# A change to a kernel

A Trainium2 kernel in Tile for eight cores. Each change is traced through the code before it is run; then its result is given, and at the end why.

## The inputs

From the reference program:

~~~python
D_MODEL = 2048
BATCH = 1
SEQ = 512
DEPTH = 1
CHUNK = 64
CONV_WIDTH = D_MODEL
CONV_K = 3
SSM_WIDTH = D_MODEL // 2
SSM_GROUP = 16
SSM_GROUPS = SSM_WIDTH // SSM_GROUP
SSM_STATE = 64
DT_MIN = 0.001
DT_MAX = 0.1
RMS_EPS = 1e-6
_SIZES = (CONV_WIDTH, CONV_WIDTH, CONV_WIDTH, CONV_WIDTH,
          SSM_WIDTH, SSM_WIDTH,
          D_MODEL, D_MODEL)
N_IN = int(sum(_SIZES))
SPLITS = tuple(int(s) for s in np.cumsum(_SIZES)[:-1])
D_MIX = D_MODEL
WIDTH_A = D_MIX // 2
WIDTH_B = D_MIX - WIDTH_A
CHUNK_2 = 128
HEADS_A = 8
DH_A = WIDTH_A // HEADS_A
HEADS_B = 16
DH_B = WIDTH_B // HEADS_B
Q_BLOCK = 128
EPS = 1e-6
SPLIT_SIZES = (WIDTH_A, WIDTH_A, WIDTH_A, WIDTH_B, WIDTH_B, WIDTH_B, WIDTH_B, HEADS_B)
D_IN = sum(SPLIT_SIZES)
_drawn_inputs = setup_float32
def setup_float32(seed=0):
    out = dict(first_inputs(seed))
    for name, value in second_inputs(seed + 1).items():
        if name != "x":
            out[name + "_2"] = value
    return out
def setup_float32(seed=0):
    import zlib
    import numpy as np
    out = dict(_drawn_inputs(seed))
    spreads = {}
    factors = {'norm_g': 5.152,
     'a_re': 64.0,
     'a_im': 64.0,
     'log_dt': 64.0,
     'b_re': 64.0,
     'b_im': 64.0,
     'c_re': 64.0,
     'c_im': 64.0,
     'b_glu': 200.0,
     'b_ada_2': 4.881,
     'ln_v_b_2': 8.0,
     'd_skip': 3.435,
     'w_glu': 4.84,
     'w_out_b': 2.993}
    for name, (base, spread) in spreads.items():
        noise = np.random.default_rng([zlib.crc32(name.encode()), seed]).standard_normal(out[name].shape)
        drawn = base * np.exp(spread * noise) if base else spread * noise
        out[name] = __import__('jax').numpy.asarray(drawn.astype(out[name].dtype))
    for name, factor in factors.items():
        out[name] = (out[name] * factor).astype(out[name].dtype)
    return out
def setup_inputs():
    return {k: jnp.asarray(v).astype(jnp.bfloat16) for k, v in setup_float32(0).items()}
~~~

## The kernel

This version passes the check below. Parts that the changes do not touch are left out, as marked.

~~~python
import math
import numpy as np
import concourse.bass as bass
from concourse import mybir
_AX = ("core_a", "core_b", "hbm")
def input_shard_spec():
    col3 = (None, None, _AX)
    grp = (None, _AX, None)
    return {
        "x": col3, "norm_g": (None, _AX),
        "conv_w": col3, "w_out_a": col3, "w_glu": col3, "w_out_b": col3, "w_o": col3, "w_out_2": col3,
        "a_re": grp, "a_im": grp, "log_dt": (None, _AX),
        "b_re": (None, _AX, None, None), "b_im": (None, _AX, None, None),
        "c_re": (None, _AX, None, None), "c_im": (None, _AX, None, None),
        "d_skip": grp, "b_glu": (None, _AX), "final_g": (_AX,),
        "norm_g_2": (None, _AX), "ln_v_g_2": (None, _AX), "ln_v_b_2": (None, _AX),
        "w_s_2": (None, _AX, None, None), "b_s_2": (None, _AX, None), "b_f_2": (None, _AX),
        "final_g_2": (_AX,),
    }
def kernel(tc, ins, outs):
    nc = tc.nc
    BF, F32 = mybir.dt.bfloat16, mybir.dt.float32
    A = mybir.AluOpType
    ACT = mybir.ActivationFunctionType
    X = mybir.AxisListType.X
    V, S, G, T, SY = nc.vector, nc.scalar, nc.gpsimd, nc.tensor, nc.sync
    out = outs[0]
    GRP = [list(range(8))]
    D, EPS, TWO_PI = 2048, 1e-6, 6.283184
    MAGIC = 12582912.0
# ... lines 31 to 46 left out
    with es:
# ... lines 48 to 53 left out
        ET = mybir.EngineType
        es.enter_context(tc.manual_schedule(engines={ET.PE, ET.DVE, ET.Activation, ET.SP, ET.Pool}))
        def acc(shape, dt=F32):
            return pacc.tile(shape, dt, name="acc", tag="acc")
        def aux(shape, dt=F32):
            return paux.tile(shape, dt, name="aux", tag="aux")
        def sb(shape, dt, name, tag=None, bufs=None):
            kw = {}
            if bufs:
                kw["bufs"] = bufs
            return ap_.tile(shape, dt, name=name, tag=tag or name, **kw)
        def table(name):
            S.preload_act_table_set(name)
        xs = sb([128, 4, 256], BF, "xs", tag="xq")
        SY.dma_start(out=xs[:], in_=ins["x"][0].rearrange("(k p) n -> p k n", p=128))
        cb = cp.tile([128, 448], BF, name="cb")
        S.dma_start(out=cb[:, 0:128], in_=cb_d[:, 0:128])
        gcb = cp.tile([128, 2], BF, name="gcb")
        S.dma_start(out=gcb[:], in_=ins["norm_g"][0].rearrange("(b p) -> p b", p=128))
        pid = SY.partition_id()
        def slab(i):
            return wp.tile([128, 16, 258 if i == 5 else 256], BF, name="w", tag="w%d" % i)
        def wcol(src, off, n):
            return src[0, :, bass.ds(pid * n + off, n)].rearrange("(k p) n -> p k n", p=128)
        def wfull(src):
            return src[0].rearrange("(k p) n -> p k n", p=128)
# ... lines 80 to 85 left out
        prow2 = cp.tile([8, 128], BF, name="prow2")
        SY.dma_start(out=prow2[0:4, :], in_=ins["a_re"][0].rearrange("(q a) p -> q (a p)", a=2))
        SY.dma_start(out=prow2[4:8, :], in_=ins["a_im"][0].rearrange("(q a) p -> q (a p)", a=2))
        ldt = cp.tile([4, 2], BF, name="ldt")
        SY.dma_start(out=ldt[:], in_=ins["log_dt"][0].rearrange("(q a) -> q a", a=2))
        prow = cp.tile([64, 128], BF, name="prow")
# ... lines 92 to 99 left out
        cf = cp.tile([128, 580], F32, name="cf")
        epst = cp.tile([128, 2], F32, name="epst")
# ... lines 102 to 110 left out
        def warm(n):
            for _ in range(n):
                T.matmul(p_wz[:], lhsT=wz[:, 0:128], rhs=wz[:], start=True, stop=True)
# ... lines 114 to 118 left out
        gcol = cp.tile([128, 2], F32, name="gcol")
# ... lines 120 to 122 left out
        hT = gp_.tile([128, 8, 2, 512], BF, name="hT", tag="gA")
        sxg = gp_.tile([128, 8, 4], F32, name="sxg")
        shg = gp_.tile([128, 8, 2], F32, name="shg")
        ybg = gp_.tile([128, 8, 512], BF, name="ybg")
        yag = gp_.tile([128, 8, 2, 512], BF, name="yag", tag="gB")
        yb2g = gp_.tile([128, 8, 512], BF, name="yb2g")
        def bc(cc, i, dst, src, pat):
            cc.remote_dma_broadcast_einops(dst, src, remote_sem=cc.sems[i], repeat=pat)
            cc.wait_inc(cc.sems[i], 16, acquire=[dst])
# ... lines 132 to 148 left out
        bre = cp.tile([128, 4, 16], BF, name="bre")
        bim = cp.tile([128, 4, 16], BF, name="bim")
# ... lines 151 to 156 left out
        def gated_slab(i):
            t = slab(i)
            V.tensor_copy(t[0:1, 0, 0:1], hown[0:1, 1, 511:512])
            return t
# ... lines 161 to 171 left out
        cfb = cp.tile([128, 388], BF, name="cfb")
        SY.dma_start(out=cfb[:], in_=cf_d[:, :])
        cld = cp.tile([128, 2, 2, 64], BF, name="cld")
# ... lines 175 to 181 left out
        def load_ad(s):
            t = slab(0) if s == 2 else gated_slab((4, 6)[s])
            SY.dma_start(out=t[:, :, 0:256], in_=wcol(ins["w_ada_2"], 2048 * s, 256))
            w_ad.append(t)
# ... lines 186 to 194 left out
        bad_bc = cp.tile([128, 256], BF, name="bad_bc")
        SY.dma_start(out=bad_bc[:], in_=ins["b_ada_2"][0, bass.ds(pid * 256 + 4096, 256)].unsqueeze(0).partition_broadcast(128))
        fg_bc = cp.tile([128, 256], BF, name="fg_bc")
        SY.dma_start(out=fg_bc[:], in_=ins["final_g"][:].unsqueeze(0).partition_broadcast(128))
        fg2_bc = cp.tile([128, 256], BF, name="fg2_bc")
        SY.dma_start(out=fg2_bc[:], in_=ins["final_g_2"][:].unsqueeze(0).partition_broadcast(128))
        lnb_bc = cp.tile([128, 128], BF, name="lnb_bc")
        SY.dma_start(out=lnb_bc[:], in_=ins["ln_v_b_2"][:, :].partition_broadcast(128))
        bf_bc = cp.tile([128, 2], BF, name="bf_bc")
        SY.dma_start(out=bf_bc[:], in_=ins["b_f_2"][:, :].partition_broadcast(128))
        wsl = cp.tile([128, 128], BF, name="wsl")
        SY.dma_start(out=wsl[:], in_=ins["w_s_2"][0, 0])
        bsr = cp.tile([1, 128], BF, name="bsr")
# ... lines 208 to 224 left out
        def load_late(src, which):
# ... lines 226 to 238 left out
            else:
                late["w2"] = slab(4)
                V.tensor_copy(late["w2"][0:1, 0, 0:1], src)
                for q in range(2):
                    SY.dma_start(out=late["w2"][:, 8 * q:8 * q + 8, 0:256], in_=wfull(ins["w_out_2"])[:, 8 * q:8 * q + 8])
        def proj(w, coff):
            ps = acc([128, 512])
            for kt in range(16):
                T.matmul(ps[:], lhsT=w[:, kt, coff:coff + 128], rhs=hT[:, kt // 2, kt % 2, :], start=(kt == 0), stop=(kt == 15))
            return ps
        ps_v = [acc([128, 512]) for _ in range(2)]
        def v_piece(c, hh):
            o = slice(256 * hh, 256 * hh + 256)
            for b in range(2):
                for r in range(8):
                    T.matmul(ps_v[b][:, o], lhsT=w_v[:, 2 * r + c, 128 * b:128 * b + 128], rhs=hT[:, r, c, o],
                             start=(r + c + hh == 0), stop=(r + c == 8), skip_group_check=True)
# ... lines 256 to 260 left out
        ldrow = cp.tile([4, 2, 64], BF, name="ldrow")
        V.tensor_copy(ldrow[:], ldt[:].unsqueeze(2).to_broadcast([4, 2, 64]))
        pc = cp.tile([128, 8], F32, name="pc")
# ... lines 264 to 289 left out
        def turns(ap, scr):
            V.tensor_scalar(scr, ap, MAGIC, MAGIC, A.add, A.subtract)
            yield
            V.tensor_tensor(ap, ap, scr, A.subtract)
        def weave(*gens):
            gens = list(gens)
            while gens:
                for g in list(gens):
                    try:
                        next(g)
                    except StopIteration:
                        gens.remove(g)
# ... lines 302 to 322 left out
        def split2(dst, src):
            V.tensor_copy(dst[:, 0], src)
            V.tensor_tensor(dst[:, 1], src, dst[:, 0], A.subtract)
        def bcast_rows(ps, hl, n):
            for k in range(n):
                for w in range(2):
                    T.matmul(ps[:, 128 * k:128 * k + 128], lhsT=hl[:, w, k:k + 1].to_broadcast([128, 128]), rhs=identb,
                             start=(k + w == 0), stop=(w == 1), skip_group_check=True)
        def scales():
            V.tensor_copy(sxs[:, 0], sx[:])
            yield
            V.tensor_tensor(sxs[:, 1], sx[:], sxs[:, 0], A.subtract)
            yield
# ... lines 336 to 422 left out
        qc = cp.tile([128, 34], F32, name="qc")
# ... lines 424 to 433 left out
        def conv(b):
            V.scalar_tensor_tensor(cn[:, b], cv[:, b, 1:513], cwc(1, b), cn[:, b], A.mult, A.add)
            V.scalar_tensor_tensor(cn[:, b], cv[:, b, 2:514], cwc(2, b), cn[:, b], A.mult, A.add)
            G.tensor_tensor(cn[:, b], cn[:, b], rx[:], A.mult)
# ... lines 438 to 453 left out
        for ri in range(2):
# ... lines 455 to 459 left out
            else:
                S.copy(bt[:, ri], p_bt[:])
        ctb = sb([128, 2, 128], BF, "ctb")
        p_ct = aux([128, 2, 128], BF)
        for ri in range(2):
            T.transpose(p_ct[:, ri], cld[:, ri].rearrange("p a b -> p (a b)"), identb)
        V.tensor_copy(ctb[:, 0], p_ct[:, 0])
        V.tensor_scalar(ctb[:, 1], p_ct[:, 1], -1.0, None, A.mult)
        ps_z = proj(w_uz, 128)
        zth = sb([128, 512], BF, "zth", tag="sgz", bufs=2)
# ... lines 470 to 479 left out
        ctm = sb([128, 2, 128], F32, "ctm")
        G.tensor_tensor(ctm[:], ctb[:], glm.unsqueeze(1).to_broadcast([128, 2, 128]), A.mult)
        cow = sb([128, 2, 4, 16], F32, "cow")
        ctv = ctm[:].rearrange("p r (g a c) -> p r g a c", g=4, a=2)
# ... lines 484 to 507 left out
        for hh in range(2):
            p_k = aux([128, 4, 128])
            for t in range(4):
                for ri in range(2):
                    T.matmul(p_k[:, t], lhsT=bazf[:, 4 * hh + t, ri], rhs=ctb[:, ri], start=(ri == 0), stop=(ri == 1))
            S.copy(kl[:, 4 * hh:4 * hh + 4], p_k[:])
        G.tensor_scalar(dg0[:], identf, qc[:, 32:33], None, A.mult)
# ... lines 515 to 520 left out
        def ada_mv(s):
            for b in range(2):
                for kt in range(16):
                    T.matmul(p_m[:, 2 * s + b:2 * s + b + 1], lhsT=w_ad[s][:, kt, 128 * b:128 * b + 128], rhs=cndb[:, kt:kt + 1],
                             start=(kt == 0), stop=(kt == 15), skip_group_check=True)
# ... lines 526 to 546 left out
        def za(b):
            ps = proj(w_za, 128 * b)
            zt = sb([128, 512], BF, "zt", tag="sgz", bufs=2)
            zr = sb([128, 512], F32, "zr", tag=("zr1", "zr0")[b])
            V.tensor_tensor(zr[:], ps[:], rx[:], A.mult)
            S.activation(zt[:], zr[:], ACT.Tanh, scale=0.5)
            zp = sb([128, 512], BF, "zp", tag=("yb2", "sgl")[b])
            V.scalar_tensor_tensor(zp[:], zt[:], 1.0, zr[:], A.add, A.mult)
            V.tensor_tensor(ya[:, b], zp[:], cn[:, b], A.mult)
            bc(cc, 4 + b, yag[:, :, b], ya[:, b], "R p t -> S p R t")
# ... lines 557 to 576 left out
        def sgate(dst, w, b):
            ps = proj(w, 128 * b)
            zr = sb([128, 512], F32, "zr", tag=("zr1", "zr0")[b])
            V.tensor_tensor(zr[:], ps[:], rx[:], A.mult)
            S.activation(dst[:, b], zr[:], ACT.Tanh, scale=0.5)
# ... lines 582 to 606 left out
        mg = gp_.tile([128, 2, 2, 8, 256], BF, name="mg", tag="gA")
        h2g = gp_.tile([128, 2, 2, 8, 258], BF, name="h2g")
        stg = gp_.tile([128, 2, 8, 4], F32, name="stg")
# ... lines 610 to 636 left out
        FB = ((w_qk, 0), (w_qk, 128), (late["ug"], 0), (late["ug"], 128))
# ... lines 638 to 645 left out
        def shift_a():
            p_s = aux([128, 4])
            for i, o in enumerate((0, 130)):
                for kt in range(16):
                    T.matmul(p_s[:, i:i + 1], lhsT=w_nv[:, kt, o:o + 128], rhs=sht[:, kt:kt + 1], start=(kt == 0), stop=(kt == 15))
            for kt in range(16):
                T.matmul(p_s[:, 2:4], lhsT=sht[:, kt:kt + 1].to_broadcast([128, 128]), rhs=w_nv[:, kt, 128:130], start=(kt == 0), stop=(kt == 15))
            split2(shl, p_s[:, 0:2])
            V.tensor_tensor(shb[:, 128:130], p_s[:, 2:4], bf_bc[:], A.add)
        def shift_b():
            p_sh = aux([128, 256])
            bcast_rows(p_sh, shl, 2)
            S.copy(shb[:, 0:128], p_sh[:, 0:128])
            S.copy(shb[:, 130:258], p_sh[:, 128:256])
# ... lines 660 to 662 left out
        def w_o(h, b):
            tk = slice(256 * h, 256 * h + 256)
            ps = acc([128, 256])
            for k in range(2):
                for r in range(8):
                    T.matmul(ps[:], lhsT=w_wo[:, 2 * r + k, 128 * b:128 * b + 128], rhs=mg[:, h, k, r],
                             start=(r + k == 0), stop=(r + k == 8))
            V.scalar_tensor_tensor(x1[b][:, tk], ps[:], 0.5, xotf[:, b, tk], A.mult, A.add)
            V.tensor_scalar(h2o[:, h, b], x1[b][:, tk], coef[:, b:b + 1], None, A.mult)
            bc(cc, 4 + 2 * h + b, h2g[:, h, b, :, 0:256], h2o[:, h, b], "R p t -> S p R t")
            S.activation(sqs[h][:, 0, b], x1[b][:, tk], ACT.Square)
            S.activation(sqs[h][:, 1, b], x1[b][:, tk], ACT.Square, scale=qc[:, 16 + b:17 + b])
        def w_o_stats(h):
            p_st = aux([128, 4])
            for t in range(2):
                for q in range(2):
                    for b in range(2):
                        T.matmul(p_st[:, 2 * t + q:2 * t + q + 1], lhsT=sqs[h][:, q, b, 128 * t:128 * t + 128], rhs=onesb[:, 0:1],
                                 start=(b == 0), stop=(b == 1))
            sto = sb([128, 4], F32, "sto", bufs=2)
            V.tensor_copy(sto[:], p_st[:])
            bc(cc, 8 + h, stg[:, h], sto[:], "R p s -> S p R s")
# ... lines 685 to 687 left out
        FB = FB + ((late["g2"], 0),)
# ... lines 689 to 692 left out
        w_o(1, 1)
        load_late(h2o[0:1, 1, 1, 0:1], "w2")
        w_w2 = late["w2"]
        rs1 = sb([128, 2, 2, 2], F32, "rs1")
        rb = sb([128, 512], F32, "rb", tag="rx")
# ... lines 698 to 704 left out
        I32 = mybir.dt.int32
        def rsq(x, shape, E, n=3):
            y = sb(shape, F32, "rsy", bufs=2)
            u = sb(shape, F32, "rsu", bufs=2)
            E.tensor_scalar(y[:].bitcast(I32), x.bitcast(I32), -0.5, float(0x5F3759DF), A.mult, A.add)
            yield
            for it in range(n):
                E.tensor_tensor(u[:], y[:], y[:], A.mult)
                yield
                if E is V:
                    V.scalar_tensor_tensor(u[:], u[:], -0.5, x, A.mult, A.mult)
                    yield
                    V.scalar_tensor_tensor(x if it == n - 1 else y[:], u[:], 1.5, y[:], A.add, A.mult)
                    yield
                else:
                    E.tensor_tensor(u[:], u[:], x, A.mult)
                    E.tensor_scalar(u[:], u[:], -0.5, 1.5, A.mult, A.add)
                    E.tensor_tensor(x if it == n - 1 else y[:], u[:], y[:], A.mult)
        R1 = lambda tb: rs1[:, tb // 2, tb % 2, 0:1]
        RR = lambda tb: rs1[:, tb // 2, tb % 2, 1:2]
        dgs = {}
        def stats(h):
# ... lines 727 to 735 left out
            yield
            yield from rsq(q, [128, 2, 2], V)
            dg = sb([128, 2, 2], BF, "dg", bufs=2)
            V.tensor_copy(dg[:, 0], q[:, :, 1])
# ... lines 740 to 742 left out
        def stats2(h):
            p_r = aux([128, 256])
            bcast_rows(p_r, dgs[h], 2)
            S.copy(rb[:, 256 * h:256 * h + 256], p_r[:])
        lst = [sb([128, 2, 2], F32, "lst", bufs=2) for _ in range(2)]
        gvs = [sb([128, 2, 128], F32, "gv_", tag=("vs", "cv")[h]) for h in range(2)]
        tvs = [sb([128, 2, 130], F32, "tv", bufs=2) for h in range(2)]
        def nv_mm(h, t):
            ps = acc([128, 258])
            for k in range(2):
                for r in range(8):
                    T.matmul(ps[:], lhsT=h2g[:, h, k, r, 128 * t:128 * t + 128], rhs=w_nv[:, 2 * r + k],
                             start=(r + k == 0), stop=(r + k == 8))
            return ps
        def nv_ev(h, t, ps):
            tb = 2 * h + t
            tv, gv_ = tvs[h], gvs[h]
            V.scalar_tensor_tensor(tv[:, t], ps[:, 0:130], RR(tb), shb[:, 0:130], A.mult, A.add)
            V.scalar_tensor_tensor(vn[:, tb], ps[:, 130:258], RR(tb), shb[:, 130:258], A.mult, A.add)
            S.activation(gv_[:, t], tv[:, t, 0:128], ACT.Gelu, accum_out=lst[h][:, t, 0:1])
            sj = sb([128, 128], BF, "sj", tag="ctb")
            S.activation(sj[:], gv_[:, t], ACT.Square, accum_out=lst[h][:, t, 1:2])
            if t == 1:
                bc(cc, h, lng[:, h], lst[h][:].rearrange("p t s -> p (t s)"), "R p s -> S p R s")
        def fm_mm(h, i):
            w, o = FB[i]
            n = 256 if h else 257
            ps = acc([128, n])
            for k in range(2):
                for r in range(8):
                    T.matmul(ps[:], lhsT=w[:, 2 * r + k, o:o + 128], rhs=h2g[:, h, k, r, 0:n], start=(r + k == 0), stop=(r + k == 8))
            if h == 0:
                V.tensor_copy(bfm[:, i:i + 1], ps[:, 256:257])
                if i == 0:
                    V.tensor_scalar(bfm[:, 5:6], ps[:, 256:257], -0.125, None, A.mult)
                if i > 2:
                    V.tensor_scalar(bfh[:, i:i + 1], ps[:, 256:257], 0.5, None, A.mult)
            return ps
        def fm_t(h, i, ps):
            t = sb([128, 256], F32, "fmt", tag=("ut", "sp", "sgl")[i % 3])
            V.tensor_tensor(t[:], ps[:, 0:256], rb[:, 256 * h:256 * h + 256], A.mult)
            return t
        def q_ev(h, ps):
            t = fm_t(h, 0, ps)
            for hd in range(2):
                hs = slice(64 * hd, 64 * hd + 64)
                S.activation(qz[hs, hd, 256 * h:256 * h + 256], t[hs], ACT.Identity, scale=-0.125, bias=bfm[hs, 5:6])
        def k_ev(h, ps):
            t = fm_t(h, 1, ps)
            S.activation(kt_[:, 256 * h:256 * h + 256], t[:], ACT.Identity, bias=bfm[:, 1:2])
        quads = [sb([128, 4, 256], F32, "quad", tag=("um", "xq")[h]) for h in range(2)]
        yos = [sb([128, 2, 256], BF, "yo", tag=("yb2", "zbs")[h]) for h in range(2)]
        def u_ev(h, ps):
            t = fm_t(h, 2, ps)
            S.activation(quads[h][:, 0], t[:], ACT.Gelu, bias=bfm[:, 2:3])
        def ga1(h, ps):
            t = fm_t(h, 3, ps)
            S.activation(quads[h][:, 1], t[:], ACT.Tanh, scale=0.5, bias=bfh[:, 3:4])
            return t
        def ga2(h, t):
            qd = quads[h]
            V.tensor_scalar(qd[:, 2], t[:], bfm[:, 3:4], None, A.add)
            V.scalar_tensor_tensor(qd[:, 2], qd[:, 1], 1.0, qd[:, 2], A.add, A.mult)
            V.tensor_tensor(qd[:, 0], qd[:, 0], qd[:, 2], A.mult)
        def gb1(h, ps):
            qd = quads[h]
            t = fm_t(h, 4, ps)
            S.activation(qd[:, 1], t[:], ACT.Tanh, scale=0.5, bias=bfh[:, 4:5])
            return t
        def gb2(h, t):
            qd = quads[h]
            V.tensor_scalar(qd[:, 3], t[:], bfm[:, 4:5], None, A.add)
            V.scalar_tensor_tensor(qd[:, 3], qd[:, 1], 1.0, qd[:, 3], A.add, A.mult)
        mns, vls, mus, mxs = {}, {}, {}, {}
        def forget_a(h):
            zf = tvs[h][:, :, 128:130]
            mn = sb([128, 2, 2], F32, "mn", bufs=2)
            V.scalar_tensor_tensor(mn[:], zf, -1.0, zf, A.mult, A.min)
            S.activation(mn[:], mn[:], ACT.Exp)
            S.activation(mn[:], mn[:], ACT.Ln, bias=epst[:, 1:2])
            V.tensor_scalar(zf, zf, 0.0, None, A.min)
            mns[h] = mn
        def forget_m(h):
            zf, mn = tvs[h][:, :, 128:130], mns[h]
            V.tensor_tensor(mn[:], zf, mn[:], A.subtract)
            mh = sb([128, 2, 2, 2], BF, "mh", bufs=2)
            V.tensor_copy(mh[:, 0], mn[:])
            V.tensor_tensor(mh[:, 1], mn[:], mh[:, 0], A.subtract)
            mns[h] = mh
        def forget_b(h):
            mh = mns[h]
            p_f = aux([128, 2, 256])
            for hd in range(2):
                lh = lambda w, t: mh[:, w, t, hd:hd + 1].to_broadcast([128, 128])
                for w in range(2):
                    T.matmul(p_f[:, hd, 0:128], lhsT=lh(w, 0), rhs=cfb[:, 0:128], start=(w == 0), stop=(w == 1))
                for w in range(2):
                    T.matmul(p_f[:, hd, 128:256], lhsT=lh(w, 0), rhs=onesb, start=(w == 0), stop=False)
                    T.matmul(p_f[:, hd, 128:256], lhsT=lh(w, 1), rhs=cfb[:, 0:128], start=False, stop=(w == 1))
            if h == 0:
                S.copy(nf[:, :, 0:256], p_f[:])
            else:
                for hd in range(2):
                    S.activation(nf[:, hd, 256:512], p_f[:, hd], ACT.Identity, bias=nf[:, hd, 255:256])
        def sgu(h, E):
            ls = sb([128, 2, 2], F32, "ls", bufs=2)
            V.tensor_reduce(ls[:].rearrange("p t s -> p (t s)"), lng[:, h].rearrange("p r s -> p s r"), X, A.add)
            yield
            mu = sb([128, 2], F32, "mu", bufs=2)
            E.tensor_scalar(mu[:], ls[:, :, 0], 1.0 / 1024, None, A.mult)
            yield
            vr = sb([128, 2], F32, "vr", bufs=2)
            E.tensor_tensor(vr[:], mu[:], mu[:], A.mult)
            yield
            E.tensor_scalar(ls[:, :, 1], ls[:, :, 1], 1.0 / 1024, None, A.mult)
            E.tensor_tensor(vr[:], ls[:, :, 1], vr[:], A.subtract)
            yield
            E.tensor_scalar(vr[:], vr[:], 0.0, EPS, A.max, A.add)
            yield
            yield from rsq(vr[:], [128, 2], E)
            mus[h] = (mu, vr)
        def sgu_v(h):
            mu, vr = mus[h]
            vls[h] = []
            for t in range(2):
                vl = sb([128, 128], BF, "vl", bufs=2)
                V.tensor_scalar(vl[:], gvs[h][:, t], mu[:, t:t + 1], vr[:, t:t + 1], A.subtract, A.mult)
                vls[h].append(vl)
        def sgu2(h):
            ps = aux([128, 256])
            for t in range(2):
                T.matmul(ps[:, 128 * t:128 * t + 128], lhsT=vls[h][t][:], rhs=wt[:], start=True, stop=True)
            mx_ = sb([128, 2, 128], F32, "mx_")
            V.scalar_tensor_tensor(mx_[:], ps[:].rearrange("p (t c) -> p t c", t=2), lg5[:],
                                   btl[:].unsqueeze(1).to_broadcast([128, 2, 128]), A.mult, A.add)
            mxs[h] = mx_
        def sgu3(h):
            mx_ = mxs[h]
            V.tensor_tensor(yos[h][:, 0], mx_[:].rearrange("p t c -> p (t c)"), quads[h][:, 0], A.mult)
            bc(cc, 2 + 2 * h, yg[:, h, 0], yos[h][:, 0], "R p t -> S p R t")
        prs, sms, ons = {}, {}, {}
        def att_l(qb):
            K = 128 * (qb + 1)
            prs[qb] = sb([128, 2, 512], BF, "pr", tag=("t4a", "hown")[qb % 2])
            sms[qb] = sb([128, 4], F32, "sm", bufs=2)
            for hd in range(2):
                hs = slice(64 * hd, 64 * hd + 64)
                ps = acc([128, 512])
                T.matmul(ps[:, 0:K], lhsT=qz[:, hd, 128 * qb:128 * qb + 128], rhs=kt_[:, 0:K], start=True, stop=False, skip_group_check=True)
                T.matmul(ps[:, K - 128:K], lhsT=identb, rhs=cmask, start=False, stop=True, skip_group_check=True)
                lg = sb([128, 512], F32, "lg", tag=("ang", "trg")[hd])
                mx = sms[qb][:, hd:hd + 1]
                sm = sms[qb][:, 2 + hd:3 + hd]
                V.tensor_tensor_reduce(lg[:, 0:K], ps[:, 0:K], nf[:, hd, 0:K], 1.0, 3.0e38, A.add, A.min, mx)
                S.activation(prs[qb][:, hd, 0:K], lg[:, 0:K], ACT.Exp, scale=-1.0, bias=mx, accum_out=sm)
        ptl = {}
        def att_t(qb):
            ptl[qb] = []
            V.reciprocal(sms[qb][:, 2:4], sms[qb][:, 2:4])
            for hd in range(2):
                pt = aux([128, 4, 128], BF)
                for kb in range(qb + 1):
                    T.transpose(pt[:, kb], prs[qb][:, hd, 128 * kb:128 * kb + 128], identb)
                pts = sb([128, 4, 128], BF, "pts", tag=("kl", "rho")[hd])
                (S.copy if hd and qb > 1 else V.tensor_copy)(pts[:, 0:qb + 1], pt[:, 0:qb + 1])
                ptl[qb].append(pts)
        def att_v(qb):
            on = sb([128, 128], BF, "on", bufs=2)
            po = aux([128, 128])
            for hd in range(2):
                hs = slice(64 * hd, 64 * hd + 64)
                for kb in range(qb + 1):
                    T.matmul(po[:, hs], lhsT=ptl[qb][hd][:, kb], rhs=vn[:, kb, hs], start=(kb == 0), stop=(kb == qb))
            V.scalar_tensor_tensor(on[:].rearrange("p (h d) -> p h d", h=2), po[:].rearrange("p (h d) -> p h d", h=2), 0.5,
                                   sms[qb][:, 2:4].unsqueeze(2).to_broadcast([128, 2, 64]), A.mult, A.mult)
            ons[qb] = on
        def att_f(qb):
            h, t = qb // 2, qb % 2
            o = slice(128 * t, 128 * t + 128)
            p_o = aux([128, 128], BF)
            T.transpose(p_o[:], ons[qb][:], identb)
            V.tensor_tensor(yos[h][:, 1, o], p_o[:], quads[h][:, 3, o], A.mult)
            bc(cc, (3, 14, 5, 15)[qb], yg[:, h, 1, :, o], yos[h][:, 1, o], "R p t -> S p R t")
        pfin = {}
        def w2(tb, a):
            h, t = tb // 2, tb % 2
            first = tb not in pfin
            if first:
                pfin[tb] = acc([128, 256])
            for r in range(8):
                T.matmul(pfin[tb][:], lhsT=yg[:, h, a, r, 128 * t:128 * t + 128], rhs=w_w2[:, 8 * a + r, 0:256],
                         start=(first and r == 0), stop=(not first and r == 7))
        def run(g):
            for _ in g:
                pass
        pays, sos, oos = {}, {}, {}
        def final_a(tb):
            ps = pfin[tb]
            x2 = sb([128, 256], F32, "x2", tag="sgz", bufs=2)
            V.tensor_tensor(x2[:], ps[:], x1n[:, tb], A.add)
            pay = sb([128, 256], BF, "pay", bufs=2)
            sj2 = sb([128, 256], BF, "sj2", tag="mx_")
            ps2 = sb([128, 1], F32, "ps2", bufs=2)
            S.activation(sj2[:], x2[:], ACT.Square, accum_out=ps2[:])
            V.tensor_tensor(pay[:], x2[:], fg2_bc[:], A.mult)
            pays[tb] = (pay, ps2)
        def final_b(tb):
            pay, ps2 = pays[tb]
            bc(cc, 10 + tb, osg[:, tb], ps2[:], "R p c -> S p (R c)")
            bc(cc, 6 + tb, og[:, tb], pay[:], "R p c -> S p R c")
        def final(tb):
            final_a(tb)
            final_b(tb)
        def out_scale(tb):
            so = sb([128, 1], F32, "so", bufs=2)
            V.tensor_reduce(so[:], osg[:, tb], X, A.add)
            if tb == 0:
                G.tensor_scalar(so[:], so[:], 1.0 / D, EPS, A.mult, A.add)
                run(rsq(so[:], [128, 1], G))
            else:
                S.activation(so[:], so[:], ACT.Ln, scale=1.0 / D, bias=epsc)
                S.activation(so[:], so[:], ACT.Exp, scale=-0.5)
            sos[tb] = so
        def out_part(tb, q, E):
            if tb not in oos:
                oos[tb] = sb([128, 8, 256], BF, "oo", tag=("um", "bt", "xq", "baz")[tb])
            oo, so = oos[tb], sos[tb]
            if E is V:
                V.tensor_scalar(oo[:, 4 * q:4 * q + 4], og[:, tb, 4 * q:4 * q + 4], so[:], None, A.mult)
            else:
                S.activation(oo[:, 4 * q:4 * q + 4], og[:, tb, 4 * q:4 * q + 4], ACT.Copy, scale=so[:])
            SY.dma_start(out=out[0, 128 * tb:128 * tb + 128, 1024 * q:1024 * q + 1024],
                         in_=oo[:, 4 * q:4 * q + 4].rearrange("p r c -> p (r c)"))
        def gate_w2(i):
            G.tensor_tensor(w_w2[:, 2 * i:2 * i + 2, 0:256], w_w2[:, 2 * i:2 * i + 2, 0:256],
                            gate[:].unsqueeze(1).to_broadcast([128, 2, 256]), A.mult)
        def resid(tb):
            p_xn = aux([128, 256])
            for b in range(2):
                T.transpose(p_xn[:, 128 * b:128 * b + 128], x1[b][:, 128 * tb:128 * tb + 128], identf)
            S.activation(x1n[:, tb], p_xn[:], ACT.Copy, scale=R1(tb))
            G.tensor_tensor(x1n[:, tb], x1n[:, tb], fg_bc[:], A.mult)
        table("gelu_and_others")
        run(stats(0))
        ps0 = nv_mm(0, 0)
        w_o_stats(1)
        _ctx.close()
        yg = gp_.tile([128, 2, 2, 8, 256], BF, name="yg", tag="gB")
        og = gp_.tile([128, 4, 8, 256], BF, name="og", tag="gA")
        osg = gp_.tile([128, 4, 8], F32, name="osg")
        lng = gp_.tile([128, 2, 8, 4], F32, name="lng")
        cc = _ctx.enter_context(tc.collective(replica_groups=GRP, shared_outs=[yg[:], og[:], osg[:], lng[:]], sems=16))
        nv_ev(0, 0, ps0)
        nv_ev(0, 1, nv_mm(0, 1))
        psu = fm_mm(0, 2)
        stats2(0)
        u_ev(0, psu)
        table("natural_log_exp_and_others")
        forget_a(0)
        table("exp_and_others")
        psq = fm_mm(0, 0)
        gate_w2(0)
        gate_w2(1)
        forget_m(0)
        q_ev(0, psq)
        psk = fm_mm(0, 1)
        k_ev(0, psk)
        weave(stats(1), sgu(0, V))
        sgu_v(0)
        for i in range(2, 8):
            gate_w2(i)
        psa = fm_mm(0, 3)
        forget_b(0)
        ga2(0, ga1(0, psa))
        psb = fm_mm(0, 4)
        stats2(1)
        att_l(0)
        gb2(0, gb1(0, psb))
        psn = nv_mm(1, 0)
        sgu2(0)
        sgu3(0)
        att_l(1)
        att_t(0)
        psn1 = nv_mm(1, 1)
        resid(0)
        resid(1)
        att_v(0)
        table("gelu_and_others")
        nv_ev(1, 0, psn)
        psu = fm_mm(1, 2)
        nv_ev(1, 1, psn1)
        att_t(1)
        att_f(0)
        u_ev(1, psu)
        table("natural_log_exp_and_others")
        forget_a(1)
        table("exp_and_others")
        psq = fm_mm(1, 0)
        run(sgu(1, G))
        att_v(1)
        q_ev(1, psq)
        forget_m(1)
        psk = fm_mm(1, 1)
        att_f(1)
        k_ev(1, psk)
        forget_b(1)
        resid(2)
        resid(3)
        w2(0, 0)
        w2(0, 1)
        final(0)
        psa = fm_mm(1, 3)
        sgu_v(1)
        sgu2(1)
        ta_ = ga1(1, psa)
        att_l(3)
        att_l(2)
        out_scale(0)
        psb = fm_mm(1, 4)
        att_t(3)
        ga2(1, ta_)
        sgu3(1)
        gb2(1, gb1(1, psb))
        out_part(0, 0, V)
        w2(1, 0)
        att_v(3)
        att_t(2)
        out_part(0, 1, S)
        table("natural_log_exp_and_others")
        w2(1, 1)
        att_f(3)
        att_v(2)
        final_a(1)
        w2(2, 0)
        att_f(2)
        final_b(1)
        w2(3, 0)
        w2(3, 1)
        final(3)
        w2(2, 1)
        final(2)
        out_scale(1)
        out_part(1, 0, V)
        out_part(1, 1, V)
        out_scale(3)
        out_part(3, 0, V)
        out_part(3, 1, V)
        out_scale(2)
        out_part(2, 0, V)
        out_part(2, 1, S)
        _ctx.close()
~~~

## The check

Each version is built for the chip and then run in the instruction-level simulator with its race detector on. The run must end, and the outputs must be finite and agree with the reference within bounds. A version can fail by a data race, a semaphore race, a deadlock, NaN or inf, wrong values, a read of memory that it has not written, or a refusal by the build. The simulator fills memory that was never written with NaN and refuses most reads of bytes that still belong to an earlier tile. Tile gives a tile its slot at its first write; tiles of one tag take their slots in the order in which the code first writes them, while other ready work may be reordered; a deadlock over slots is found when the kernel is built.

## Change 1, to the kernel above

~~~diff
--- before.py
+++ after.py
@@ -941,7 +941,7 @@
             x2 = sb([128, 256], F32, "x2", tag="sgz", bufs=2)
             V.tensor_tensor(x2[:], ps[:], x1n[:, tb], A.add)
             pay = sb([128, 256], BF, "pay", bufs=2)
-            sj2 = sb([128, 256], BF, "sj2", tag="mx_")
+            sj2 = sb([128, 256], BF, "sj2", tag="ctb")
             ps2 = sb([128, 1], F32, "ps2", bufs=2)
             S.activation(sj2[:], x2[:], ACT.Square, accum_out=ps2[:])
             V.tensor_tensor(pay[:], x2[:], fg2_bc[:], A.mult)
@@ -958,7 +958,7 @@
             V.tensor_reduce(so[:], osg[:, tb], X, A.add)
             if tb == 0:
                 G.tensor_scalar(so[:], so[:], 1.0 / D, EPS, A.mult, A.add)
-                run(rsq(so[:], [128, 1], G))
+                run(rsq(so[:], [128, 1], G, 2))
             else:
                 S.activation(so[:], so[:], ACT.Ln, scale=1.0 / D, bias=epsc)
                 S.activation(so[:], so[:], ACT.Exp, scale=-0.5)
@@ -1049,33 +1049,34 @@
         resid(2)
         resid(3)
         w2(0, 0)
+        sgu_v(1)
         w2(0, 1)
+        sgu2(1)
+        att_l(3)
         final(0)
-        psa = fm_mm(1, 3)
-        sgu_v(1)
-        sgu2(1)
-        ta_ = ga1(1, psa)
-        att_l(3)
         att_l(2)
         out_scale(0)
-        psb = fm_mm(1, 4)
+        psa = fm_mm(1, 3)
+        ta_ = ga1(1, psa)
         att_t(3)
         ga2(1, ta_)
         sgu3(1)
-        gb2(1, gb1(1, psb))
+        psb = fm_mm(1, 4)
+        att_v(3)
+        tb_ = gb1(1, psb)
+        att_t(2)
+        gb2(1, tb_)
+        w2(1, 0)
+        att_f(3)
+        att_v(2)
+        w2(1, 1)
+        final_a(1)
+        att_f(2)
+        final_b(1)
         out_part(0, 0, V)
-        w2(1, 0)
-        att_v(3)
-        att_t(2)
         out_part(0, 1, S)
         table("natural_log_exp_and_others")
-        w2(1, 1)
-        att_f(3)
-        att_v(2)
-        final_a(1)
         w2(2, 0)
-        att_f(2)
-        final_b(1)
         w2(3, 0)
         w2(3, 1)
         final(3)
~~~

### Trace

1. Hunks in order.
 - `final_a`: `sj2` ([128,256] BF, 512 bytes) moves from tag `mx_` to tag `ctb`.
 - `out_scale(0)`: `rsq` on GpSimd gets n=2.
 - Schedule: `sgu_v(1)`, `sgu2(1)` and `att_l(3)` come before `final(0)`; `fm_mm(1,3)` and `ga1` come after `out_scale(0)`; `fm_mm(1,4)`, `gb1` and `gb2` are spread around `att_v(3)` and `att_t(2)`; `w2(1,*)`, `final_a(1)`, `att_f(2)` and `final_b(1)` come before `out_part(0,*)` and the table load, with `w2(2,0)` after it.

2. Tag `ctb`. The first tile is [128,2,128] BF, 512 bytes, so the slot does not grow. `sj` in `nv_ev` also uses it and is written only by ScalarE; the last is in `nv_ev(1,1)`, before `final(0)`. The SSM readers of the original `ctb` precede that. No `sj2` has a reader, so each release follows one ScalarE instruction.

3. Tag `mx_`. Is a live tile overwritten? The second `mx_` is written in `sgu2(1)` and read in `sgu3(1)`, with `final(0)` now in between. An `sj2` on that tag would have waited for a later VectorE read, but the new tag removes it. The first `mx_` was read in `sgu3(0)`, long before.

4. `rsq` with n=2. Trip it=0 writes `y`; it=1 equals n-1 and writes `x`, so `so` receives the result. The seed error is about 3.4%, then about 0.17%, then about 5e-6. The output is BF, so this is not visible. The GpSimd branch has no inner yields, and `run` drains it either way.

5. Acc slots. `pfin[0]` is now open while `att_l(3)` takes two acc tiles, and its evacuation `V.tensor_tensor(x2[:], ps[:], x1n[:, tb], A.add)` sits behind both reduces on VectorE. Can the second logit matmul wait for `pfin[0]`'s slot? The pool's depth is in left-out lines. The printed order `psn = nv_mm(1, 0)`, `att_l(1)`, `psn1 = nv_mm(1, 1)`, `att_v(0)`, `nv_ev(1, 0, psn)` keeps `psn` open across three further acc tiles. With three rotating slots, `psn1` would wait for `psn` while VectorE waited in `att_v(0)` for later TensorE work. So rotation needs four; with slots taken from those free, hd1 could use hd0's. `pfin[0]` is open across two only. Then l2a, l2b, psa, psb and pfin1 are each consumed promptly; psb spans only `att_v(3)`, which is aux.

6. Aux and attention tiles. `sgu2(1)` evacuates at once. `att_t(3)` fills `kl` and `rho`; `att_v(3)` reads them before `att_t(2)` rewrites them. `sm` has two buffers for qb 3 and 2, and `sms[1]` was last read in `att_v(1)`. `on` has two buffers, and `att_f(3)` precedes `att_v(2)`. All of this keeps its relative order.

7. Quads of h=1. `ga1` writes `qd[:,1]`, `ga2` reads it, then `gb1` rewrites it: still in that order. `sgu3(1)` follows both `ga2` and `sgu2(1)`. `att_f(3)` reads `quads[1][:,3]` after `gb2(1, tb_)`. The `fmt` tiles use `ut` for i=3 and `sp` for i=4, so they do not collide.

8. `sgu_v(1)` early. `mus[1]` exists after `run(sgu(1, G))`. VectorE waits for GpSimd, whose work needs only the earlier VectorE reduce. `vl` has two buffers, freed by `sgu2(0)`.

9. Broadcasts. The order before was 10, 6, 4, 15, 5, 11, 7; after, 10, 6, 4, 15, 5, 11, 7. It is identical, and no index gains a second use within this collective. `out_scale(0)` waits on 10, sent in `final(0)` before it on every core, and none of that core's sends depend on a later VectorE instruction. `out_part(0,*)` waits on 6, also sent earlier.

10. PSUM groups. `w2(1,0)` starts the group and `w2(1,1)` ends it; `att_f(3)` and `att_v(2)` in between write aux tiles, which are other banks. By the Trainium skill's PSUM page, `first_mm` clears only its own bank, so the partial sum stays.

11. Activation tables. `final_a(1)`'s Square now runs under `exp_and_others`, as `final(0)`'s did. Tanh and Exp precede the natural-log load; `out_scale(1)`'s Ln follows it.

12. Output tiles. `oo` 0 takes tag `um`; `quads[0]` was last read in `att_f(1)`. `so` and `pay` have two buffers in unchanged order.

13. No fault was found. The riskiest change is `att_l(3)` with `pfin[0]` still open; `psn1 = nv_mm(1, 1)`, issued while `psn` is open, closes it. The forecast is a pass, with some doubt left by the unprinted pool sizes.

Verdict before the run: it passes the check (chance of passing: 88 in 100).

### Result

The version passed the check.

## Why change 1 passed

A near version deadlocked:

~~~text
concourse.bass_interp.DeadlockException: Deadlock detected!
Tile sj2_2044 (needed by I-2046, InstActivation from kernel.py::946) is waiting for a slot of tag 'mx_' of pool 'act' (bufs=1); all of that tag's slots are held by mx__2025.
If the tiles on a line above must be live at the same time, raise bufs= for their tag or give some of them another tag.
Core 0, ins I-2048, InstRemoteDMABroadcastHostgenTriggerAnt from kernel.py::130 deadlocked waiting for instruction I-2046, InstActivation from kernel.py::946 to complete in instruction I-2048
[cut]
~~~

From that version to this one:

~~~diff
--- before.py
+++ after.py
@@ -942,5 +942,5 @@
             V.tensor_tensor(x2[:], ps[:], x1n[:, tb], A.add)
             pay = sb([128, 256], BF, "pay", bufs=2)
-            sj2 = sb([128, 256], BF, "sj2", tag="mx_")
+            sj2 = sb([128, 256], BF, "sj2", tag="ctb")
             ps2 = sb([128, 1], F32, "ps2", bufs=2)
             S.activation(sj2[:], x2[:], ACT.Square, accum_out=ps2[:])
~~~

The move of `sgu2(1)` ahead of `final(0)` is where this version could most easily have broken. `sgu2(1)` writes `mx_`, which stays live until `sgu3(1)` reads it. `final(0)` writes `sj2` in between, so `tag="ctb"` is the line that keeps the order possible.

The near version has `tag="mx_"` there. Its message says `sj2_2044` waits for a slot of `mx_` with `bufs=1`, held by `mx__2025`, which is likely the tile of `sgu2(1)`. That slot frees only after `sgu3(1)`, and the code blocks this in two ways. `sgu3(1)` needs `ga2`, which needs the Tanh of `ga1`, later on ScalarE than the Square I-2046. It also follows `out_scale(0)` on VectorE, whose reduce reads `osg`. The `cc.wait_inc` in `bc` holds no engine itself, but this core's later reads of the buffer in `acquire=` wait for the count. I-2048, likely the `osg` broadcast, waits for I-2046.

Before change 1, `final(0)` stood ahead of `sgu2(1)`, so the Square took the slot and freed it first.

The rule, from the message, is that a tile waits while all slots of its tag are held. Tag `ctb` is safe: its previous user `sj`, in `nv_ev(1,1)`, has no reader and is written by ScalarE alone, and 512 bytes fit the first tile.

On a chip. No chip run of this version is shown, and a pass in the simulator leaves that open.

The trace in hindsight. The forecast was right. Step 3 decided it: `mx_` is live across `final(0)` and the new tag removes the wait, although the step does not follow that wait round to its cycle. Step 13 ranks another place as riskiest.

Step 9 is false in "none of that core's sends depend on a later VectorE instruction": the send on 4 in `sgu3(1)` reads a product written on VectorE after the reduce of `out_scale(0)`. Of the sends that the step lists, only those on 10 and 6 are free of that. Step 11 is false in "Tanh and Exp precede the natural-log load": `out_scale(1)`, `out_scale(3)` and `out_scale(2)` run `ACT.Exp` after it, in a set that holds exp and ln.

Step 5 inferred the acc depth from passing code; the pool line is left out. The pass settles that doubt, since a deadlock over slots is found when the kernel is built.

To carry over. When a schedule move puts a tile's write before another function and its last read after it, check whether that function first writes a tile of the same single-buffer tag, and whether the last read depends on work queued behind that write.
